# Padding and row layout of the hidden-state tiles and the stage pools, with a new lag and rate for the block sums and a deeper split lookahead in the second FFN matmul

A Trainium2 kernel in Tile, reviewed for correctness before it was run.

## The reference

~~~python
import jax, jax.numpy as jnp
from jax import lax
import numpy as np
D_MODEL = 1024
BATCH = 1
SEQ = 128
DEPTH = 2
DEC_BATCH = 1
DEC_SEQ = 512
PAST_LEN = 128
GRID_W = 64
HEAD_DIM = 64
ATTN_WIDTH = D_MODEL // 2
N_HEADS = ATTN_WIDTH // HEAD_DIM
N_KV_HEADS = 2
GROUP = N_HEADS // N_KV_HEADS
KV_WIDTH = N_KV_HEADS * HEAD_DIM
WINDOW = 128
BLOCK = 128
GM_WIDTH = D_MODEL // 4
GM_HEADS = 4
GM_DIM = GM_WIDTH // GM_HEADS
CHUNK = 128
POOL_WIDTH = D_MODEL // 4
POOL_WINDOWS = (2, 4, 8, 16)
POOL_DIM = POOL_WIDTH // len(POOL_WINDOWS)
MIX_WIDTH = ATTN_WIDTH + GM_WIDTH + POOL_WIDTH
IN_WIDTH = ATTN_WIDTH + 2 * KV_WIDTH + 2 * GM_WIDTH + POOL_WIDTH
SPLITS = (ATTN_WIDTH, ATTN_WIDTH + KV_WIDTH, ATTN_WIDTH + 2 * KV_WIDTH,
          ATTN_WIDTH + 2 * KV_WIDTH + GM_WIDTH, ATTN_WIDTH + 2 * KV_WIDTH + 2 * GM_WIDTH)
D_FF = 2816
N_MOD = 9
EPS = 1e-6
ROPE_BASE = 10000.0
NEG_INF = -1e30
ATTN_SCALE = HEAD_DIM ** -0.5
kernel_name = "hymba_macaron_prefix_dit_step"
def rms_norm(x, g):
    xf = x.astype(jnp.float32)
    y = xf * lax.rsqrt(jnp.mean(xf * xf, axis=-1, keepdims=True) + EPS)
    return (y * g.astype(jnp.float32)).astype(x.dtype)
def adaln(cvec, w_mod_l, b_mod_l):
    m = jax.nn.silu(cvec) @ w_mod_l + b_mod_l
    return m.reshape(cvec.shape[0], N_MOD, D_MODEL)
def modulate(h, mod, j):
    return h * (1 + mod[:, j + 1][:, None, :]) + mod[:, j][:, None, :]
def swiglu(h, w1, w2):
    g, u = jnp.split(h @ w1, 2, axis=-1)
    return (jax.nn.silu(g) * u) @ w2
def ffn_half(x, mod, j, g_pre, g_post, w1, w2):
    h = modulate(rms_norm(x, g_pre), mod, j)
    return x + 0.5 * mod[:, j + 2][:, None, :] * rms_norm(swiglu(h, w1, w2), g_post)
def axial_rope_tables(n_tok):
    rows = n_tok // GRID_W
    t = jnp.arange(rows * GRID_W, dtype=jnp.int32)
    row = (t // GRID_W).astype(jnp.float32)
    col = (t % GRID_W).astype(jnp.float32)
    nf = HEAD_DIM // 4
    inv = ROPE_BASE ** (-jnp.arange(nf, dtype=jnp.float32) / nf)
    ang = jnp.concatenate([row[:, None] * inv, col[:, None] * inv], axis=-1)
    return jnp.cos(ang), jnp.sin(ang)
def apply_axial_rope(x, cos, sin):
    S = x.shape[1]
    nf = HEAD_DIM // 4
    shape = (1, S) + (1,) * (x.ndim - 3) + (nf,)
    out = []
    for a in range(2):
        z = x[..., a * 2 * nf:(a + 1) * 2 * nf]
        z1, z2 = z[..., :nf], z[..., nf:]
        cs = cos[:, a * nf:(a + 1) * nf].reshape(shape).astype(x.dtype)
        sn = sin[:, a * nf:(a + 1) * nf].reshape(shape).astype(x.dtype)
        out += [z1 * cs - z2 * sn, z2 * cs + z1 * sn]
    return jnp.concatenate(out, axis=-1)
def sink_column(sink, lead_shape):
    s = sink.astype(jnp.float32).reshape(N_KV_HEADS, GROUP)[None, :, :, None, None]
    return jnp.broadcast_to(s, lead_shape + (1,))
def project(h, w_in):
    B, S, _ = h.shape
    q, k, v, gu, gv, pl = jnp.split(h @ w_in, SPLITS, axis=-1)
    q = q.reshape(B, S, N_KV_HEADS, GROUP, HEAD_DIM)
    k = k.reshape(B, S, N_KV_HEADS, HEAD_DIM)
    v = v.reshape(B, S, N_KV_HEADS, HEAD_DIM)
    return q, k, v, gu, gv, pl
def context_attention(q, k, v, sink):
    B, S = q.shape[:2]
    nblk = S // BLOCK
    qb = q.reshape(B, nblk, BLOCK, N_KV_HEADS, GROUP, HEAD_DIM).swapaxes(0, 1)
    def one(qblk):
        s = jnp.einsum('bqkgd,bskd->bkgqs', qblk, k).astype(jnp.float32) * ATTN_SCALE
        p = jax.nn.softmax(jnp.concatenate([s, sink_column(sink, s.shape[:-1])], axis=-1), axis=-1)
        return jnp.einsum('bkgqs,bskd->bqkgd', p[..., :-1].astype(v.dtype), v)
    o = lax.map(one, qb)
    return o.swapaxes(0, 1).reshape(B, S, ATTN_WIDTH)
def latent_attention(q, k, v, ck, cv, sink):
    B, S = q.shape[:2]
    nblk = S // BLOCK
    pad = ((0, 0), (BLOCK, BLOCK), (0, 0), (0, 0))
    kp = jnp.pad(k, pad)
    vp = jnp.pad(v, pad)
    qb = q.reshape(B, nblk, BLOCK, N_KV_HEADS, GROUP, HEAD_DIM).swapaxes(0, 1)
    qoff = jnp.arange(BLOCK, dtype=jnp.int32)
    koff = jnp.arange(3 * BLOCK, dtype=jnp.int32)
    n_band = 3 * BLOCK
    def one(args):
        i, qblk = args
        kb = lax.dynamic_slice_in_dim(kp, i * BLOCK, n_band, axis=1)
        vb = lax.dynamic_slice_in_dim(vp, i * BLOCK, n_band, axis=1)
        qpos = i * BLOCK + qoff
        kpos = i * BLOCK - BLOCK + koff
        valid = (kpos[None, :] >= 0) & (kpos[None, :] < S) & (jnp.abs(qpos[:, None] - kpos[None, :]) <= WINDOW)
        s_lat = jnp.einsum('bqkgd,bskd->bkgqs', qblk, kb).astype(jnp.float32) * ATTN_SCALE
        s_lat = jnp.where(valid, s_lat, NEG_INF)
        s_ctx = jnp.einsum('bqkgd,bckd->bkgqc', qblk, ck).astype(jnp.float32) * ATTN_SCALE
        p = jax.nn.softmax(jnp.concatenate([s_lat, s_ctx, sink_column(sink, s_lat.shape[:-1])], axis=-1), axis=-1)
        o = jnp.einsum('bkgqs,bskd->bqkgd', p[..., :n_band].astype(vb.dtype), vb)
        return o + jnp.einsum('bkgqc,bckd->bqkgd', p[..., n_band:-1].astype(cv.dtype), cv)
    o = lax.map(one, (jnp.arange(nblk, dtype=jnp.int32), qb))
    return o.swapaxes(0, 1).reshape(B, S, ATTN_WIDTH)
def chunk_gmlp(u, v, w_s, b_s):
    B, S, _ = v.shape
    n = S // CHUNK
    vh = v.reshape(B, n, CHUNK, GM_HEADS, GM_DIM).astype(jnp.float32)
    vh = (vh * lax.rsqrt(jnp.mean(vh * vh, axis=-1, keepdims=True) + EPS)).astype(v.dtype)
    z = jnp.einsum('hpq,bnqhd->bnphd', w_s, vh) + b_s.T[None, None, :, :, None]
    return u * z.reshape(B, S, GM_WIDTH)
def multiscale_pool(h, w_pool, scale):
    B, S, C = h.shape
    hf = h.astype(jnp.float32)
    cs = jnp.concatenate([jnp.zeros((B, 1, C), jnp.float32), jnp.cumsum(hf, axis=1)], axis=1)
    t = jnp.arange(S, dtype=jnp.int32)
    outs = []
    for g, w in enumerate(POOL_WINDOWS):
        lo = jnp.clip(t - w // 2, 0, S)
        hi = jnp.clip(t + w // 2, 0, S)
        cg = cs[..., g * POOL_DIM:(g + 1) * POOL_DIM]
        mean = (cg[:, hi] - cg[:, lo]) / (hi - lo).astype(jnp.float32)[None, :, None]
        d = (mean - hf[..., g * POOL_DIM:(g + 1) * POOL_DIM]).astype(h.dtype)
        outs.append(d @ w_pool[g])
    return jnp.concatenate(outs, axis=-1) * scale
def merge_heads(attn, gu, gv, pl, w_s, b_s, w_pool, pool_scale, w_out):
    a = chunk_gmlp(gu, gv, w_s, b_s)
    p = multiscale_pool(pl, w_pool, pool_scale)
    return jnp.concatenate([attn, a, p], axis=-1) @ w_out
def setup_inputs(seed: int = 0) -> dict:
    key = jax.random.key(seed)
    ks = jax.random.split(key, 18)
    f = jnp.float32
    nrm = lambda k, shape, s: jax.random.normal(k, shape, f) * s
    return {
        "x_prompt": nrm(ks[0], (BATCH, SEQ, D_MODEL), 1.0),
        "x_sample": nrm(ks[1], (DEC_BATCH, DEC_SEQ, D_MODEL), 1.0),
        "cache_k": nrm(ks[2], (DEC_BATCH, DEPTH, PAST_LEN, N_KV_HEADS, HEAD_DIM), 1.0),
        "cache_v": nrm(ks[3], (DEC_BATCH, DEPTH, PAST_LEN, N_KV_HEADS, HEAD_DIM), 1.0),
        "c": nrm(ks[4], (DEC_BATCH, D_MODEL), 1.0),
        "c_ctx": nrm(ks[5], (D_MODEL,), 1.0),
        "w_mod": nrm(ks[6], (DEPTH, D_MODEL, N_MOD * D_MODEL), 0.5 * D_MODEL ** -0.5),
        "b_mod": nrm(ks[7], (DEPTH, N_MOD * D_MODEL), 0.02),
        "norm_w": 1.0 + nrm(ks[8], (DEPTH, 6, D_MODEL), 0.02),
        "w_in": nrm(ks[9], (DEPTH, D_MODEL, IN_WIDTH), D_MODEL ** -0.5),
        "w_out": nrm(ks[10], (DEPTH, MIX_WIDTH, D_MODEL), MIX_WIDTH ** -0.5),
        "attn_sink": nrm(ks[11], (DEPTH, N_HEADS), 0.5),
        "w_spatial": nrm(ks[12], (DEPTH, GM_HEADS, CHUNK, CHUNK), CHUNK ** -0.5),
        "b_spatial": 1.0 + nrm(ks[13], (DEPTH, GM_HEADS, CHUNK), 0.02),
        "w_pool": nrm(ks[14], (DEPTH, len(POOL_WINDOWS), POOL_DIM, POOL_DIM), POOL_DIM ** -0.5),
        "pool_scale": 1.0 + nrm(ks[15], (DEPTH, POOL_WIDTH), 0.02),
        "ffn_w1": nrm(ks[16], (DEPTH, 2, D_MODEL, 2 * D_FF), D_MODEL ** -0.5),
        "ffn_w2": nrm(ks[17], (DEPTH, 2, D_FF, D_MODEL), D_FF ** -0.5),
    }
def reference(x_prompt, x_sample, cache_k, cache_v, c, c_ctx, w_mod, b_mod, norm_w, w_in, w_out,
              attn_sink, w_spatial, b_spatial, w_pool, pool_scale, ffn_w1, ffn_w2):
    y = x_prompt
    new_k, new_v = [], []
    for l in range(DEPTH):
        mod = adaln(c_ctx[None, :], w_mod[l], b_mod[l])
        y = ffn_half(y, mod, 0, norm_w[l, 0], norm_w[l, 1], ffn_w1[l, 0], ffn_w2[l, 0])
        h = modulate(rms_norm(y, norm_w[l, 2]), mod, 3)
        q, k, v, gu, gv, pl = project(h, w_in[l])
        attn = context_attention(q, k, v, attn_sink[l])
        out = merge_heads(attn, gu, gv, pl, w_spatial[l], b_spatial[l], w_pool[l], pool_scale[l], w_out[l])
        y = y + mod[:, 5][:, None, :] * rms_norm(out, norm_w[l, 3])
        y = ffn_half(y, mod, 6, norm_w[l, 4], norm_w[l, 5], ffn_w1[l, 1], ffn_w2[l, 1])
        new_k.append(k)
        new_v.append(v)
    y_prompt = y
    new_cache_k = jnp.stack(new_k, axis=1)
    new_cache_v = jnp.stack(new_v, axis=1)
    cos, sin = axial_rope_tables(x_sample.shape[1])
    z = x_sample
    for l in range(DEPTH):
        mod = adaln(c, w_mod[l], b_mod[l])
        z = ffn_half(z, mod, 0, norm_w[l, 0], norm_w[l, 1], ffn_w1[l, 0], ffn_w2[l, 0])
        h = modulate(rms_norm(z, norm_w[l, 2]), mod, 3)
        q, k, v, gu, gv, pl = project(h, w_in[l])
        q = apply_axial_rope(q, cos, sin)
        k = apply_axial_rope(k, cos, sin)
        attn = latent_attention(q, k, v, cache_k[:, l], cache_v[:, l], attn_sink[l])
        out = merge_heads(attn, gu, gv, pl, w_spatial[l], b_spatial[l], w_pool[l], pool_scale[l], w_out[l])
        z = z + mod[:, 5][:, None, :] * rms_norm(out, norm_w[l, 3])
        z = ffn_half(z, mod, 6, norm_w[l, 4], norm_w[l, 5], ffn_w1[l, 1], ffn_w2[l, 1])
    y_sample = z
    return (y_prompt, y_sample, new_cache_k, new_cache_v)
_drawn_inputs = setup_inputs
def setup_inputs(seed=0):
    import zlib
    import numpy as np
    out = dict(_drawn_inputs(seed))
    spreads = {}
    factors = {'cache_k': 3.923,
     'cache_v': 3.312,
     'norm_w': 2.7,
     'attn_sink': 8.0,
     'b_spatial': 8.0,
     'pool_scale': 8.0}
    for name, (base, spread) in spreads.items():
        noise = np.random.default_rng([zlib.crc32(name.encode()), seed]).standard_normal(out[name].shape)
        drawn = base * np.exp(spread * noise) if base else spread * noise
        out[name] = __import__('jax').numpy.asarray(drawn.astype(out[name].dtype))
    for name, factor in factors.items():
        out[name] = (out[name] * factor).astype(out[name].dtype)
    return out
~~~

## The kernel before

This version passed the check below.

Parts that the change does not touch are left out, as marked.

~~~python
from contextlib import ExitStack, nullcontext
import numpy as np
import concourse.bass as bass
import concourse.tile as tile
from concourse import mybir
F32 = mybir.dt.float32
F32R = mybir.dt.float32r
BF16 = mybir.dt.bfloat16
AF = mybir.ActivationFunctionType
ALU = mybir.AluOpType
AX = mybir.AxisListType
P = 128
D = 1024
KD = 8
FF = 2816
NF = 22
EPS = 1e-6
NT = 5
CTX = 4
GA = (0, 1)
GB = (2, 3, 4)
WA = 256
WB = 384
NEG = -1e30
OB = {0: (4, 5), 1: (6, 7), 2: (0, 1), 3: (2, 3), 4: (4, 5)}
N_AONLY = (7, 0, 5, 5, 0, 7)
ADA_LAG = 30
ADA_RATE = 0.65
ADA_LATE = {0: (2,), 2: (3,), 3: (4, 5), 5: ()}
ADA_RATE2 = 0.7
BLOCKS = (2, 3, 5)
S_LAG, S_RATE = 30, 0.5
FREE = 1
MISC0 = (8, 9, 10, 11, 0, 1, 2, 3, 4, 5, 6, 7)
TAIL_A, TAIL_B, TAIL = 4, 1, 3
BROW = 98
T_GATE = (3, 1)
T_START, T_GAP, X_AT, B_GAP = 3000, 2000, 0, 500
KEEP_F, KEEP_C = 2, 4
IN_ORDER = ((2, 0, 1), (1, 0, 2))
OUT_ORDER = ([0, 1, 2, 3, 4, 5, 6, 7], [4, 5, 6, 7, 0, 1, 2, 3])
MIX = [
    dict(misc_ctx=(8,), misc_out=(8, 9), skew=2, order=(1, 2, 3, 4), pool_a=0, pool_b=0, pool_o=4, norm="AP",
         skew_b=4),
    dict(misc_ctx=(8,), misc_out=(8, 9), skew=4, order=(1, 3, 2, 4), pool_a=2, pool_b=0, pool_o=2, norm="PP",
         skew_b=2),
]
STG = [
# ... lines 49 to 55 left out
C_ID = 0
C_INVW = 128
C_COS = 132
C_SIN = 388
C_EDGE = 644
C_W = 676
C_ML = 676
C_MR = 804
C_ALL = 932
def const_table():
    t = np.zeros((P, C_ALL), np.float32)
    t[:, C_ID:C_ID + P] = np.eye(P, dtype=np.float32)
    q = np.arange(P)[:, None]
    k = np.arange(P)[None, :]
    t[:, C_ML:C_ML + P] = np.where(k >= q, 0.0, NEG)
    t[:, C_MR:C_MR + P] = np.where(k <= q, 0.0, NEG)
    nf = 16
    inv = np.float32(10000.0) ** (-np.arange(nf, dtype=np.float32) / np.float32(nf))
    for i in range(4):
        pos = i * P + np.arange(P)
        for a, val in enumerate(((pos // 64).astype(np.float32), (pos % 64).astype(np.float32))):
            ang = (val[:, None] * inv).astype(np.float32)
            c, s = np.cos(ang), np.sin(ang)
            b = C_COS + 64 * i + 32 * a
# ... lines 80 to 94 left out
    t[:, C_INVW + 2] = -0.5
    return t
def behind(tc, gen, offset):
    while True:
# ... lines 99 to 106 left out
def run(main, *bgs):
    st = [[g, rate, 0.0, False] for g, rate in bgs]
    for ns in main:
        for b in st:
# ... lines 111 to 119 left out
def beside(main, bg, rate):
    due = 0.0
    for ns in main:
        due += ns * rate
        while bg and due > 0:
            try:
                due -= next(bg)
            except StopIteration:
                bg = None
        yield ns
    if bg:
# ... lines 131 to 138 left out
class Builder:
    def __init__(self, ctx, tc, a, n_stage=6):
# ... lines 141 to 144 left out
        pool = lambda name, bufs, **kw: ctx.enter_context(tc.tile_pool(name=name, bufs=bufs, **kw))
        self.c1 = pool("c1", 1)
        self.rawp = pool("raw", 5)
        self.wp = pool("wsp", 8)
# ... lines 149 to 153 left out
        self.PS = self.psp.tile([P, 4096], F32, name="PS")
# ... lines 155 to 157 left out
        self.xd = [self.drp.tile([P, D], F32, name=f"xd{t}", tag=f"xd{t}") for t in range(NT)]
        self.units = []
        self.plan()
        self.n_dma = 0
        self.n_split = 0
        self.n_use = 0
        self.dmas = []
        self.raws = {}
        self.spl = {}
        self.kept = {}
        self.pins = []
        self.lo_pool = 0
        self.xt = {}
        self.hT = {}
        self.md = {}
        self.rowd = {}
        self.pairs = {}
        self.kept_tmp = {}
    def bank(self, i):
        return self.PS[:, 512 * i:512 * i + 512]
    def rings(self, **kw):
        for k, v in kw.items():
            self.ring[k] = v
            self.turn[k] = 0
    def ps(self, name):
        r = self.ring[name]
        i = self.turn[name] % len(r)
        self.turn[name] += 1
        return self.bank(r[i])
    def half(self, name):
        r = self.ring[name]
        i = r[self.turn[name] % len(r)]
        self.turn[name] += 1
        return self.PS[:, 256 * i:256 * i + 256]
    def plan(self):
        a = self.a
        def ffn(l, i):
# ... lines 195 to 205 left out
            for f in range(na, NF):
                if 3 * l + 2 * i in BLOCKS:
                    for n in range(7):
                        self.units.append((("q", l, i, f, n), None))
                else:
                    f1(f)
# ... lines 212 to 216 left out
        def mix(l):
            for g in range(2):
                for n in IN_ORDER[g]:
                    if g == 1 and n == IN_ORDER[0][-1]:
                        continue
                    for k in range(KD):
                        src = a["w_in"][l, k * P:k * P + P, 512 * n:512 * n + 512]
                        self.units.append((("wi", l, n, k), [(slice(0, P), src)]))
# ... lines 225 to 239 left out
    def _dma(self, i):
        if self.units[i][1] is None:
            self.dmas.append(self.gate_dma)
            return
        t = self.rawp.tile([P, 512], F32, name="raw")
        for sl, src in self.units[i][1]:
# ... lines 246 to 252 left out
    def load_pair(self, l, i, f):
# ... lines 254 to 256 left out
        for part in range(2):
            t = self.tmpp.tile([P, D], F32, name="tmp", tag="tmp")
# ... lines 259 to 261 left out
    def combined(self, l, i, f, n):
# ... lines 263 to 267 left out
        if n == 2:
            sub(q0, r0, q0)
            self.t2 = self.sp.tile([P, 512], F32, name="t2", tag="t2")
# ... lines 271 to 277 left out
    def prefetch(self, upto):
        n = len(self.units)
        upto = min(upto, n - 1)
        while self.n_split <= upto:
            i = self.n_split
            key = self.units[i][0]
            while self.n_dma < n and len(self.raws) < 5:
                self._dma(self.n_dma)
                self.n_dma += 1
            r = self.combined(*key[1:]) if key[0] == "q" else self.raws.pop(i)
            hi = self.wp.tile([P, 512], F32R, name="whi")
            lo = self.wp.tile([P, 512], F32R, name="wlo")
            with self.after(self.ends[0]) if i in range(FREE, 12) else nullcontext():
                self.nc.scalar.activation(hi, r, AF.Copy)
            eng = self.nc.gpsimd if (self.lo_pool and i % self.lo_pool == 0) else self.nc.vector
            eng.tensor_tensor(lo, r, hi.bitcast(F32), ALU.subtract)
            self.spl[i] = (hi, lo)
            self.n_split += 1
    def unit(self, key, keep=False, pin=False):
        if key in self.kept:
            i, w = self.kept.pop(key)
# ... lines 299 to 309 left out
        self.prefetch(min(self.n_use + 5, live + 7))
        return w
    def unpin(self):
        self.pins = []
    def after(self, ins):
        return self.tc.issue_after(ins.ins if hasattr(ins, "ins") else ins)
    def split(self, hi, lo, src, eng=None):
        i0 = self.nc.scalar.activation(hi, src, AF.Copy)
        i1 = (eng or self.nc.vector).tensor_tensor(lo, src, hi.bitcast(F32), ALU.subtract)
        return i0, i1
    def mm(self, out, w, m, start, stop):
        self.nc.tensor.matmul(out, w, m, start=start, stop=stop)
    def rstd(self, ss, add=0.0):
        v = self.stp.tile([P, 1], F32, name="v")
        r = self.stp.tile([P, 1], F32, name="r")
        self.nc.gpsimd.tensor_scalar(v, ss, add, EPS, ALU.add, ALU.add)
        self.nc.gpsimd.tensor_tensor(r, v, self.mhalf, ALU.pow)
        return r
    def setup(self):
        nc, a, c1 = self.nc, self.a, self.c1
        ct = c1.tile([P, C_W], F32, name="ct")
        cc = c1.tile([P, 2, KD], F32, name="cc")
        nc.sync.dma_start(cc[:, 0, :], a["c"].rearrange("b (p k) -> p (b k)", k=KD))
        nc.sync.dma_start(cc[:, 1, :], a["c_ctx"].rearrange("(p k) -> p k", k=KD))
        nc.sync.dma_start(ct[:, 0:C_COS], a["consts"][:, 0:C_COS])
        self.ident = ct[:, C_ID:C_ID + P]
        self.mhalf = ct[:, C_INVW + 2:C_INVW + 3]
        self.ct = ct
        self.identr = c1.tile([P, P], F32R, name="identr")
        nc.vector.tensor_copy(self.identr, self.ident)
        bf = c1.tile([P, 3, P], BF16, name="bf")
        nc.vector.tensor_copy(bf[:, 0, :], self.ident)
        self.bf = bf
        self.identb, self.maskL, self.maskR = bf[:, 0, :], bf[:, 1, :], bf[:, 2, :]
        self.ones = c1.tile([P, P], F32, name="ones")
        nc.vector.memset(self.ones, 1.0)
        self.cc = c1.tile([P, 2, KD], F32, name="ccs")
        nc.scalar.activation(self.cc, cc, AF.Silu)
        self.selc = c1.tile([P, 2], F32, name="selc")
    def setup_late(self):
        nc, a = self.nc, self.a
        mk = self.c1.tile([P, 2, P], F32, name="mk")
        nc.sync.dma_start(mk, a["consts"][:, C_ML:C_ALL].rearrange("p (a b) -> p a b", a=2))
        nc.sync.dma_start(self.ct[:, C_COS:C_W], a["consts"][:, C_COS:C_W])
        nc.vector.tensor_copy(self.bf[:, 1:3, :], mk)
        self.jk = mk.rearrange("p a b -> p (a b)").bitcast(BF16)
    def rows(self, n):
        l, sub = divmod(n, 3)
        r = [("G", n, l, 3 * sub + 2, 2 * sub + 1, 1.0 if sub == 1 else 0.5)]
        if n + 1 < self.n_stage:
            l, sub = divmod(n + 1, 3)
            r += [("S", n, l, 3 * sub + 1, 2 * sub, 1.0), ("T", n, l, 3 * sub, 0, 1.0)]
        return r
    def ada(self, rows, wt, at):
        nc, a = self.nc, self.a
        for kind, n, l, j, idx, scale in rows:
# ... lines 366 to 369 left out
            accs = [at(s) for s in range(2)]
            src = a["w_mod"][l, :, cols].rearrange("(p k) n -> p k n", k=KD)
            for k in range(KD):
                w = wt()
                with self.after(self.gate_dma):
                    nc.sync.dma_start(w, src[:, k, :])
                yield 300
                for s in range(2):
                    prev = wb if k == 0 else accs[s]
                    with self.after(self.gate):
                        nc.vector.scalar_tensor_tensor(accs[s], w, self.cc[:, s, k:k + 1], prev, ALU.mult, ALU.add)
                    yield 1150
# ... lines 382 to 398 left out
            dst = self.drp.tile([2, D], F32, name=f"row{kind}{n}", tag=f"row{kind}{n}")
# ... lines 400 to 402 left out
    def load_md(self, kind, n):
        if (kind, n) not in self.rowd:
            return
        for s in range(2):
            t = self.mdp.tile([P, D], F32, name=f"md{kind}{s}", tag=f"md{kind}")
            self.nc.sync.dma_start(t, self.rowd[kind, n][s:s + 1, :].partition_broadcast(P))
            self.md[kind, s] = t
    def load_x(self, s, t):
        x = self.xp.tile([P, D], F32, name="x", tag="x")
        if s <= 0:
            src = self.a["x_prompt"][0] if t == CTX else self.a["x_sample"][0, t * P:t * P + P, :]
        else:
            src = self.xd[t]
        self.nc.sync.dma_start(x, src)
        self.xt[t] = x
    def new_h(self, g):
        w = (WA, WB + 2)[g]
        return tuple(self.c1.tile([P, KD, w], F32R, name=f"h{g}{n}", tag=f"h{g}{n}") for n in ("hi", "lo"))
    def hcol(self, t):
        g = 0 if t in GA else 1
        return g, P * (t - (GA, GB)[g][0])
    def bnd_steps(self, s, t, post, pre):
        nc = self.nc
        st = 1 if t == CTX else 0
        x = self.xt[t]
        tmp = self.tmpp.tile([P, D], F32, name="tmp", tag="tmp")
        halves = [slice(0, 512), slice(512, 1024)]
        if post:
            ss = self.stp.tile([P, 2], F32, name="ss")
            for h, hs in enumerate(halves):
                nc.scalar.activation(self.jk, self.o[t][h], AF.Square, scale=1.0 / 32, accum_out=ss[:, h:h + 1])
                nc.vector.tensor_tensor(tmp[:, hs], self.o[t][h], self.md["G", st][:, hs], ALU.mult)
            r = self.rstd(ss[:, 0:1], ss[:, 1:2])
            yield
            yield
            if not pre:
                y = self.a["y_prompt"][0] if t == CTX else self.a["y_sample"][0, t * P:t * P + P, :]
                for hs in halves:
                    nc.vector.scalar_tensor_tensor(x[:, hs], tmp[:, hs], r, x[:, hs], ALU.mult, ALU.add)
                    nc.sync.dma_start(y[:, hs], x[:, hs])
                return
            nc.vector.scalar_tensor_tensor(x, tmp, r, x, ALU.mult, ALU.add)
            yield
        ss = self.stp.tile([P, 1], F32, name="ss1")
        nc.scalar.activation(tmp, x, AF.Square, scale=1.0 / 32, accum_out=ss)
        if post:
            nc.scalar.dma_start(self.xd[t], x)
        r = self.rstd(ss)
# ... lines 451 to 456 left out
        g, c0 = self.hcol(t)
        hi, lo = self.hT[g]
        blocks = t in GB and post and s + 1 in BLOCKS
        for h in range(2):
            ps = self.ps("trA") if t in GA else self.bank(OB[t][h]) if post else self.ps("trB")
            for k in range(4):
                nc.tensor.transpose(ps[:, P * k:P * k + P], tmp[:, 512 * h + P * k:512 * h + P * k + P], self.ident)
            ks = slice(4 * h, 4 * h + 4)
            self.split(hi[:, ks, c0:c0 + P], lo[:, ks, c0:c0 + P], ps.rearrange("p (k q) -> p k q", k=4))
            if blocks and h == 0:
                nc.scalar.activation(tmp[:, 0:512], ps, AF.Copy)
            elif blocks:
                nc.vector.tensor_tensor(tmp[:, 512:D], tmp[:, 0:512], ps, ALU.add)
                self.kept_tmp[t] = tmp
            yield
    def boundary(self, s, tiles, post, pre, cost, skew=3):
        if pre:
            self.hT[0 if tiles[0] in GA else 1] = self.new_h(0 if tiles[0] in GA else 1)
        gens = [self.bnd_steps(s, t, post, pre) for t in tiles]
        w = 0
        done = [False] * len(gens)
        while not all(done):
            for i, g in enumerate(gens):
                if not done[i] and w >= skew * i:
                    try:
                        next(g)
                    except StopIteration:
                        done[i] = True
            w += 1
            yield cost
    def ffn1(self, l, i, fs, groups, keep=(), late=0):
        nc = self.nc
        wid = {0: WA, 1: WB + 2 if late else WB}
        for f in fs:
            for part in range(2):
                if groups != (0,):
                    banks = {g: self.ps("acc")[:, 0:wid[g]] for g in groups}
                elif part == 0:
                    pair = self.ps("acc")
                    banks = {0: pair[:, 0:WA]}
                else:
                    banks = {0: pair[:, WA:2 * WA]}
                if part == 0:
                    gb = banks
                else:
                    ub = banks
                for half in range(2):
                    hi, lo = self.unit(("w1", l, i, f, part, half), f in keep)
                    for k4 in range(4):
                        k = 4 * half + k4
                        ks = slice(P * k4, P * k4 + P)
                        for w, hs, first, last in ((hi, 0, k == 0, False), (hi, 1, False, False), (lo, 0, False, k == KD - 1)):
                            for g in groups:
                                self.mm(banks[g], w[:, ks], self.hT[g][hs][:, k, 0:wid[g]], first, last)
                        yield sum(wid[g] / 2.4 + 2 for g in groups) * 3
                    if part == 1 and half == 0:
                        if late == 2:
                            tb = self.stp.tile([P, 2], F32, name="tb")
                            nc.vector.tensor_copy(tb[:, 0:1], gb[1][:, WB:WB + 1])
                            nc.scalar.activation(self.act[f, 0], self.act[f, 0], AF.Silu, bias=tb[:, 0:1])
                        elif late == 1:
                            nc.scalar.activation(self.act[f, 0], gb[0], AF.Copy)
                        else:
                            for g in groups:
                                nc.scalar.activation(self.act[f, g], gb[g], AF.Silu)
            if late == 1:
                nc.scalar.activation(self.act[f, 1][:, 0:WA], ub[0], AF.Copy)
                continue
            if late == 2:
                nc.vector.tensor_copy(tb[:, 1:2], ub[1][:, WB:WB + 1])
                nc.vector.scalar_tensor_tensor(self.act[f, 0], self.act[f, 1][:, 0:WA], tb[:, 1:2], self.act[f, 0], ALU.add, ALU.mult)
                nc.scalar.activation(self.act[f, 1], gb[1][:, 0:WB], AF.Silu)
            for g in groups:
                a = self.act[f, g]
                self.gate = nc.vector.tensor_tensor(a, a, ub[g][:, 0:(WA, WB)[g]], ALU.mult)
    def sums(self):
        nc = self.nc
        k1, k2 = slice(0, 4), slice(4, 8)
        x0, x1 = (v.bitcast(F32) for v in self.hT[0])
        sub = lambda o, x, y, op=ALU.subtract: nc.vector.tensor_tensor(o, x, y, op)
        for t in GB:
# ... lines 538 to 540 left out
            if t == CTX:
                self.split(self.SZ[0][:, :, xs], self.SZ[1][:, :, xs], b)
                return
            self.split(self.S1[0][:, :, xs], self.S1[1][:, :, xs], b)
            yield 700
# ... lines 546 to 556 left out
    def sum_in_place(self):
# ... lines 558 to 560 left out
        c = self.xp.tile([P, D], F32, name="s3", tag="x").rearrange("p (k q) -> p k q", k=4)
# ... lines 562 to 566 left out
    def ffn1_blocks(self, l, i, fs):
        nc = self.nc
        add = lambda o, x, y, op=ALU.add: nc.vector.tensor_tensor(o, x, y, op)
        W = WB
        h0, h1 = self.hT[0], self.hT[1]
        lo4, hi4 = range(4), range(4, 8)
        for f in fs:
            x, y = self.act[f, 0], self.act[f, 1]
            yx, yz = y[:, 0:WA], y[:, WA:W]
            tmp = self.xp.tile([P, D], F32, name="uv", tag="x")
# ... lines 577 to 612 left out
            self.gate = add(y, y, u, ALU.mult)
    def mm_tok(self, key, tiles, order, stat, late=0, tail=1):
        n = len(order)
        self.o = getattr(self, "o", {})
        for t in tiles:
            self.o[t] = [self.bank(b) for b in OB[t]]
        def unit_mm(ci, nn, w, ts):
            sh, sl = stat(order[ci])
            for t in ts:
                i = tiles.index(t)
                cs = slice(P * i, P * i + P)
                ps = self.o[t][nn]
                self.mm(ps, sh[:, cs], w[0], ci == 0, False)
                self.mm(ps, sh[:, cs], w[1], False, False)
                self.mm(ps, sl[:, cs], w[0], False, ci == n - 1)
        ci = 0
        held = []
        keep = lambda cj: tiles == GA and cj >= n - KEEP_C
        while ci < n:
            if ci < late:
                for nn in range(2):
                    w = self.unit(key(order[ci], nn), keep(ci), True)
                    held.append((ci, nn, w))
                    unit_mm(ci, nn, w, tiles[:-1])
                    yield 650 * (len(tiles) - 1)
                if ci == late - 1:
                    for h in held:
                        unit_mm(*h, tiles[-1:])
                        yield 650
                    self.unpin()
            elif ci == n - tail:
                ws = [(cj, nn, self.unit(key(order[cj], nn), keep(cj), True)) for cj in range(ci, n) for nn in range(2)]
                for t in tiles:
                    for nn in range(2):
                        for h in ws:
# ... lines 648 to 650 left out
                self.unpin()
                return
            else:
                for nn in range(2):
                    w = self.unit(key(order[ci], nn), keep(ci))
                    unit_mm(ci, nn, w, tiles)
                    yield 650 * len(tiles)
            ci += 1
    def ffn2(self, l, i, g, last=False):
        wid = (WA, WB)[g]
        sp = {}
        order = list(range(NF))
        if g:
            order = order[NF - KEEP_C:] + order[:NF - KEEP_C]
        def ensure(f):
            while len(sp) <= min(f, NF - 1):
                q = order[len(sp)]
                hi = self.asp.tile([P, WB], F32R, name="ahi")
                a = self.act[q, g]
                if len(sp):
                    lo = self.ap.tile([P, wid], F32, name="alo", tag=f"act{g}{order[len(sp) - 1]}").bitcast(F32R)
                else:
                    lo = self.asp.tile([P, WB], F32R, name="ahi")[:, 0:wid]
                self.nc.scalar.activation(hi[:, 0:wid], a, AF.Copy)
                self.nc.vector.tensor_tensor(lo, a, hi[:, 0:wid].bitcast(F32), ALU.subtract)
                sp[q] = (hi, lo)
        def stat(f):
            ensure(order.index(f) + 1)
            return sp[f]
        ensure(0)
        yield from self.mm_tok(lambda c, n: ("w2", l, i, c, n), (GA, GB)[g], order, stat, late=1 if g else 0, tail=(TAIL_A, TAIL_B, TAIL)[g + last])
    def mix_const(self, l):
        nc, a, mp = self.nc, self.a, self.mp
        ns = mp.tile([P, 8], F32, name="nsink")
        nc.sync.dma_start(ns, a["attn_sink"][l:l + 1, :].partition_broadcast(P))
        nc.vector.tensor_scalar(ns, ns, -1.0, 1.0, ALU.mult, ALU.mult)
        self.nsink = ns
        bs = mp.tile([P, 4], F32, name="bs")
        nc.sync.dma_start(bs, a["b_spatial"][l].rearrange("h p -> p h"))
        self.bs = bs
        sc = mp.tile([P, 2], F32, name="psc")
        nc.sync.dma_start(sc, a["pool_scale"][l].rearrange("(c p) -> p c", p=P))
        self.psc = sc
        self.wsT = [mp.tile([P, 4, P], F32R, name=f"wsT{n}") for n in range(2)]
        self.wpl = [mp.tile([P, 2, P], F32R, name=f"wpl{n}") for n in range(2)]
        self.kk = [mp.tile([P, 2, 640], F32R, name=f"kk{n}") for n in range(2)]
        self.kc = [mp.tile([P, 2, P], F32R, name=f"kc{n}") for n in range(2)]
        self.V = [mp.tile([P, 5, P], F32R, name=f"V{n}") for n in range(2)]
        self.Vc = [mp.tile([P, P], F32R, name=f"Vc{n}") for n in range(2)]
        self.gu = mp.tile([P, 3, 256], F32, name="gu", tag="gu")
        self.vh = mp.tile([P, 3, 256], F32, name="vh", tag="vh")
        self.qT = {}
        self.xpad = None
    def mix_prep(self, l):
        nc, a, mp = self.nc, self.a, self.mp
        w = self.tmpp.tile([P, D], F32, name="tmp", tag="tmp")
# ... lines 707 to 726 left out
    def kv_prep(self, kv, pos, kk, V):
        nc, mp = self.nc, self.mp
        kd = [mp.tile([P, 2, 2, 64], F32R, name=f"kd{n}", tag=f"kd{n}") for n in range(2)]
        ksrc = kv[:, 0:P].rearrange("p (g d) -> p g d", g=2)
        self.split(kd[0], kd[1], ksrc.unsqueeze(2).to_broadcast([P, 2, 2, 64]))
        if pos is None:
            vh, vl = V[0], V[1]
        else:
            vh, vl = V[0][:, pos, :], V[1][:, pos, :]
        self.split(vh, vl, kv[:, P:2 * P])
        yield 1200
        c0 = 0 if pos is None else P * pos
        for n in range(2):
            pk = self.half("misc")
# ... lines 741 to 764 left out
    def inproj(self, l, g, n):
# ... lines 766 to 778 left out
        for i, t in enumerate(tiles):
            ps = pss[i]
            if n == 1:
                kv = mp.tile([P, 256], F32, name="kv", tag="kv", bufs=3)
# ... lines 783 to 785 left out
            elif n == 2:
                nc.scalar.activation(self.vh[:, i, :], ps[:, 0:256], AF.Copy)
                pl = mp.tile([P, 256], F32, name="pl", tag="pl", bufs=2)
                nc.vector.tensor_copy(pl, ps[:, 256:512])
                tasks.append(self.pl_task(t, pl))
            else:
                qf = mp.tile([P, 512], F32, name="qf", tag="qf", bufs=3)
# ... lines 793 to 797 left out
    def k_task(self, l, t, kv):
# ... lines 799 to 803 left out
        else:
            kt = self.mp.tile([P, 256], F32, name="kt", tag="kt")
# ... lines 806 to 808 left out
    def q_task(self, t, qf):
        nc = self.nc
        if t != CTX:
            tt = self.tmpp.tile([P, D], F32, name="tmp", tag="tmp")
            self.rope(qf, qf, t, 8, tt[:, 0:512], tt[:, 512:1024], nc.gpsimd)
            yield 2500
        qs = self.mp.tile([P, 8, 2, 64], F32R, name="qs", tag="qs")
        self.split(qs[:, :, 0, :], qs[:, :, 1, :], qf.rearrange("p (h d) -> p h d", h=8))
        yield 1200
        qT = self.mp.tile([P, 8, P], F32R, name="qT", tag="qT", bufs=4)
# ... lines 819 to 827 left out
    def pl_task(self, t, pl):
        nc = self.nc
        if self.xpad is None:
            self.xpad = []
            for ch in range(2):
                x = self.mdp.tile([P, D], F32, name=f"xpad{ch}", tag="mdT")
# ... lines 834 to 844 left out
    def gmlp_task(self, g):
# ... lines 846 to 849 left out
        rs = self.mp.tile([P, 12], F32, name="grs", tag="grs")
        sq, hi, lo = (self.xp.tile([P, D], F32, name=f"vhs{n}", tag="x") for n in range(3))
# ... lines 852 to 888 left out
    def pool_task(self):
# ... lines 890 to 892 left out
        for ch in range(2):
            x = self.xpad[ch]
            sA, sB = (self.mdp.tile([P, D], F32, name=n, tag="mdS") for n in ("sA", "sB"))
# ... lines 896 to 912 left out
            dh, dl = (self.mp.tile([P, 656], F32R, name=f"d{n}", tag=("gu", "vh")[n]) for n in range(2))
# ... lines 914 to 928 left out
    def att_unit(self, t, h0, nh):
# ... lines 930 to 938 left out
        if t == CTX:
            S = self.ps("S").rearrange("p (h n) -> p h n", h=nh)
        else:
            b = self.ring["S"][self.turn["S"] % len(self.ring["S"])]
            self.turn["S"] += nh
            S = self.PS[:, 512 * b:512 * (b + nh)].rearrange("p (h n) -> p h n", h=nh)[:, :, 0:n]
# ... lines 945 to 952 left out
        st = mp.tile([P, 6, 4], F32, name="ast", tag="ast", bufs=3)
# ... lines 954 to 958 left out
        pt = self.tmpp.tile([P, D], F32, name="pt", tag="tmp")
# ... lines 960 to 969 left out
        PT = {}
        w = P * nh
        per = 512 // w
        for c0 in range(0, nch, per):
# ... lines 974 to 978 left out
            th = mp.tile([P, 512], F32R, name="th", tag="th", bufs=4)
            tl = mp.tile([P, 512], F32R, name="tl", tag="tl", bufs=4)
# ... lines 981 to 999 left out
    def scale(self, eng, x, r):
        if eng == "A":
            self.nc.scalar.activation(x, x, AF.Copy, scale=r)
        else:
            (self.nc.gpsimd if eng == "P" else self.nc.vector).tensor_scalar(x, x, r, 1.0, ALU.mult, ALU.mult)
    def attention(self, tiles, cost, skew):
        units = [(t, h, 4 if t == CTX else 2) for t in tiles for h in range(0, 8, 4 if t == CTX else 2)]
        live = []
# ... lines 1008 to 1018 left out
    def first_rows(self):
# ... lines 1020 to 1023 left out
        with self.tc.tile_pool(name="st0", bufs=1, reuse_waits="tile") as sp:
            w0 = [sp.tile([P, KD, wq], F32, name=f"w0{h}") for h in range(nq)]
            g = sp.tile([P, D], F32, name="g0")
            mhl = sp.tile([P, D], F32, name="mhl")
            self.gemv_const(sp.tile([P, 256], F32, name="cst"), sp.tile([P, 256], F32R, name="sel"))
            gr = sp.tile([P, D], F32, name="gr")
# ... lines 1030 to 1035 left out
            for s in range(2):
                self.md["S", s] = self.mdp.tile([P, D], F32, name=f"mdS{s}", tag="mdS")
# ... lines 1038 to 1048 left out
            for t in GA:
                tmp[t] = self.tmpp.tile([P, D], F32, name="tmp", tag="tmp")
                ss = self.stp.tile([P, 1], F32, name="ss1")
# ... lines 1052 to 1087 left out
    def gemv(self, ps, k, w):
        c = k % 4
        o = ps[32 * c:32 * c + 32, :]
        self.nc.tensor.matmul(o, self.cst[:, k, :], w, start=k < 4, stop=k >= 4, tile_position=(0, 32 * c))
    def spread(self, ps, mhl, parts=None):
        self.nc.scalar.activation(mhl[0:BROW, :], ps[0:BROW, :], AF.Copy)
        r = slice(0, BROW + 1)
# ... lines 1095 to 1105 left out
    def first_late(self):
        nc, a = self.nc, self.a
        self.rings(r1=(2, 3))
        for s in range(2):
            self.md["T", s] = self.mdp.tile([P, D], F32, name=f"mdT{s}", tag="mdT")
        self.gemv_const(self.asp.tile([P, WB], F32R, name="ahi")[:, 0:256].bitcast(F32), self.asp.tile([P, WB], F32R, name="ahi")[:, 0:256])
        mhl = self.accsp.tile([P, D], F32, name="acc0")
        with self.after(self.first):
            nc.sync.dma_start(mhl[BROW:BROW + 1, :], a["b_mod"][0:1, 0:D])
        yield T_START
        for n in range(2):
            hs = slice(512 * n, 512 * n + 512)
            src = a["w_mod"][0, :, hs].rearrange("(p k) n -> p k n", k=KD)
            ps = self.ps("r0")
            for q in range(4):
                w = self.wmp.tile([P, D], F32, name="wmt").rearrange("p (k n) -> p k n", k=2)
                with self.after(self.dmas[T_GATE[0] + T_GATE[1] * (4 * n + q)]):
                    nc.sync.dma_start(w, src[:, 2 * q:2 * q + 2, :])
                for k in range(2):
                    with self.after(self.last_tr):
                        self.gemv(ps, 2 * q + k, w[:, k, :])
                yield T_GAP
            hl = self.accsp.tile([P, D], F32, name="acc1").bitcast(F32R)
            for s, p2 in self.spread(ps, mhl[:, hs], (hl[:, 0:512], hl[:, 512:D])):
                nc.scalar.activation(self.md["T", s][:, hs], p2, AF.Copy)
            if n == X_AT:
                with self.after(self.dmas[T_GATE[0] + T_GATE[1] * (4 * n + 3)]):
                    for t in GB:
                        self.load_x(0, t)
        yield from self.gated(self.boundary(0, GB, False, True, B_GAP))
        ps = self.ps("trB")[:, 0:2 * KD]
        for k in range(KD):
            nc.tensor.transpose(ps[:, 2 * k:2 * k + 2], self.md["T", 0][0:2, P * k:P * k + P], self.ident[0:2, 0:2])
        col = self.asp.tile([P, WB], F32R, name="ahi")[:, 0:2 * KD].bitcast(F32).rearrange("p (k q) -> p k q", k=KD)
        nc.vector.tensor_copy(col, ps.rearrange("p (k q) -> p k q", k=KD))
        hi, lo = self.hT[1]
        self.split(hi[:, :, WB:WB + 2], lo[:, :, WB:WB + 2], col)
        self.tcol = col
    def finish_first(self):
        nc = self.nc
        col = self.tcol
        hi, lo = self.hT[0]
        for b in (0, 4):
            tmp = self.tmpp.tile([P, D], F32, name="tmp", tag="tmp").rearrange("p (k q) -> p k q", k=4)
# ... lines 1150 to 1152 left out
    def gated(self, gen):
        while True:
            with self.after(self.ends[0]), self.after(self.ends[1]):
                try:
                    v = next(gen)
                except StopIteration:
                    return
            yield v
    def build(self):
# ... lines 1162 to 1165 left out
            l, sub = divmod(s, 3)
            if sub == 1:
                pend = self.mix_stage(s, l, pend)
            else:
                pend = self.ffn_stage(s, l, sub // 2, pend)
        drain(pend)
    def ffn_stage(self, s, l, i, pend):
        tc = self.tc
        last = s == self.n_stage - 1
        q = STG[s]
        na = N_AONLY[s]
        fk = list(range(max(0, na - KEEP_F), na))
        early = list(range(max(0, na - KEEP_F)))
        block = lambda pool, name: lambda *n: pool.tile([P, D], F32, name=name + "".join(map(str, n)))
        rows = [sum([self.rows(n) for n in ns if n < self.n_stage], []) for ns in ({0: (0, 1)}.get(s, ()), ADA_LATE[s])]
        with tc.tile_pool(name="actp", bufs=1, reuse_waits="tile") as ap, ExitStack() as late:
            self.ap = ap
            def pools():
                self.asp, self.wmp, self.accsp = (late.enter_context(tc.tile_pool(name=n, bufs=b, reuse_waits="tile"))
                                                  for n, b in (("asp", 4), ("wmp", 3), ("accsp", 1)))
            if s not in BLOCKS:
                pools()
            self.act = {(f, g): ap.tile([P, w], F32, name=f"act{f}", tag=f"act{g}{f}") for f in range(NF) for g, w in enumerate((WA, WB))}
            self.lo_pool = q["pool"]
            if s:
                drain(pend)
            self.rings(acc=(6, 7) if s else (4, 5, 6, 7), trA=(6, 7))
            run(self.ffn1(l, i, range(na), (0,), fk, 0 if s else 1), (pend, 1.0))
            drain(pend)
            if s == 0:
                self.finish_first()
            self.lo_pool = 0
            self.rings(acc=(0, 1, 2, 3), ada=(4,))
            if s in BLOCKS:
                with tc.tile_pool(name="sp", bufs=2, reuse_waits="tile") as sp:
                    self.sp = sp
                    self.SZ = [sp.tile([P, 4, 2 * WA + P], F32R, name=f"sz{n}", bufs=1) for n in range(2)]
                    self.S1 = [self.mdp.tile([P, D], F32, name=f"s1{n}", tag="mdG").bitcast(F32R).rearrange("p (k q) -> p k q", k=4) for n in range(2)]
                    bg = behind(tc, self.sums(), S_LAG)
                    run(self.ffn1(l, i, fk + early[:-1], (1,)), (bg, S_RATE))
                    drain(bg)
                    self.load_pair(l, i, na)
# ... lines 1208 to 1213 left out
            ada = lambda rows: behind(tc, self.ada(rows, block(self.wmp, "wmt"), block(self.accsp, "acc")), ADA_LAG)
            if s not in BLOCKS:
                bg = ada(rows[0])
                run(self.ffn1(l, i, fk + early, (1,), late=0 if s else 2))
                for f in range(na, NF):
                    run(self.ffn1(l, i, (f,), (0, 1)), (bg, ADA_RATE))
                drain(bg)
            with self.after(self.gate_dma):
                if s == 0:
                    self.setup_late()
# ... lines 1224 to 1232 left out
            for t in (3, 4):
                self.load_x(s, t)
            return self.boundary(s, GB, True, not last, 1, q["skew_b"])
    def second_pass(self, s, last, mm, bg=None):
        q = STG[s]
        if bg:
            mm = beside(mm, bg, ADA_RATE2)
        b = self.boundary(s, GA, True, not last, 1, q["skew_a"])
        next(b)
        next(b)
# ... lines 1243 to 1247 left out
    def mix_stage(self, s, l, pend):
        tc = self.tc
        last = s == self.n_stage - 1
        with tc.tile_pool(name="mixp", bufs=1, reuse_waits="tile") as mp:
# ... lines 1252 to 1295 left out
_INS = ["x_prompt", "x_sample", "cache_k", "cache_v", "c", "c_ctx", "w_mod", "b_mod", "norm_w", "w_in", "w_out",
        "attn_sink", "w_spatial", "b_spatial", "w_pool", "pool_scale", "ffn_w1", "ffn_w2"]
_OUTS = [("y_prompt", (1, 128, 1024)), ("y_sample", (1, 512, 1024)),
         ("new_cache_k", (1, 2, 128, 2, 64)), ("new_cache_v", (1, 2, 128, 2, 64))]
def build(inputs, n_stage=6):
# ... lines 1301 to 1303 left out
    for name in _INS + ["consts"]:
        v = const_table() if name == "consts" else np.ascontiguousarray(inputs[name])
        arrays[f"in_{name}"] = v
        args[name] = nc.dram_tensor(f"in_{name}", v.shape, F32, kind="ExternalInput").ap()
    for name, shape in _OUTS:
        args[name] = nc.dram_tensor(f"out_{name}", shape, F32, kind="ExternalOutput").ap()
# ... lines 1310 to 1318 left out
~~~

## The change

The change tunes layout and scheduling without touching the arithmetic. The hidden-state tiles become flat buffers, and those of group 1 are evenly sized with rows 384 columns wide, or 386 only in the first stage where two extra columns are carried. Small spacer tiles move the following tiles and pools to other addresses. The block sums are pushed further behind the main matmul stream, and ffn2 splits its activations two steps ahead instead of one, so that the tensor engine waits less often.

~~~diff
--- before.py
+++ after.py
@@ -28,9 +28,9 @@
 ADA_RATE = 0.65
 ADA_LATE = {0: (2,), 2: (3,), 3: (4, 5), 5: ()}
 ADA_RATE2 = 0.7
 BLOCKS = (2, 3, 5)
-S_LAG, S_RATE = 30, 0.5
+S_LAG, S_RATE = 400, 0.45
 FREE = 1
 MISC0 = (8, 9, 10, 11, 0, 1, 2, 3, 4, 5, 6, 7)
 TAIL_A, TAIL_B, TAIL = 4, 1, 3
 BROW = 98
@@ -171,8 +171,9 @@
         self.hT = {}
         self.md = {}
         self.rowd = {}
         self.pairs = {}
+        self.gap = None
         self.kept_tmp = {}
     def bank(self, i):
         return self.PS[:, 512 * i:512 * i + 512]
     def rings(self, **kw):
@@ -345,8 +346,9 @@
         nc.vector.memset(self.ones, 1.0)
         self.cc = c1.tile([P, 2, KD], F32, name="ccs")
         nc.scalar.activation(self.cc, cc, AF.Silu)
         self.selc = c1.tile([P, 2], F32, name="selc")
+        c1.tile([P, 16], F32, name="gap")
     def setup_late(self):
         nc, a = self.nc, self.a
         mk = self.c1.tile([P, 2, P], F32, name="mk")
         nc.sync.dma_start(mk, a["consts"][:, C_ML:C_ALL].rearrange("p (a b) -> p a b", a=2))
@@ -414,11 +416,14 @@
         else:
             src = self.xd[t]
         self.nc.sync.dma_start(x, src)
         self.xt[t] = x
-    def new_h(self, g):
-        w = (WA, WB + 2)[g]
-        return tuple(self.c1.tile([P, KD, w], F32R, name=f"h{g}{n}", tag=f"h{g}{n}") for n in ("hi", "lo"))
+    def new_h(self, g, late=False):
+        w = (WA, WB + 2 * late)[g]
+        if g == 1 and self.gap is None:
+            self.gap = self.c1.tile([P, 16], F32, name="gap1")
+        flat = [self.c1.tile([P, KD * (WA, WB + 4)[g]], F32R, name=f"h{g}{n}", tag=f"h{g}{n}") for n in ("hi", "lo")]
+        return tuple(v[:, 0:KD * w].rearrange("p (k q) -> p k q", k=KD) for v in flat)
     def hcol(self, t):
         g = 0 if t in GA else 1
         return g, P * (t - (GA, GB)[g][0])
     def bnd_steps(self, s, t, post, pre):
@@ -470,9 +475,10 @@
                 self.kept_tmp[t] = tmp
             yield
     def boundary(self, s, tiles, post, pre, cost, skew=3):
         if pre:
-            self.hT[0 if tiles[0] in GA else 1] = self.new_h(0 if tiles[0] in GA else 1)
+            g = 0 if tiles[0] in GA else 1
+            self.hT[g] = self.new_h(g, not post)
         gens = [self.bnd_steps(s, t, post, pre) for t in tiles]
         w = 0
         done = [False] * len(gens)
         while not all(done):
@@ -674,9 +680,9 @@
                 self.nc.scalar.activation(hi[:, 0:wid], a, AF.Copy)
                 self.nc.vector.tensor_tensor(lo, a, hi[:, 0:wid].bitcast(F32), ALU.subtract)
                 sp[q] = (hi, lo)
         def stat(f):
-            ensure(order.index(f) + 1)
+            ensure(order.index(f) + 2)
             return sp[f]
         ensure(0)
         yield from self.mm_tok(lambda c, n: ("w2", l, i, c, n), (GA, GB)[g], order, stat, late=1 if g else 0, tail=(TAIL_A, TAIL_B, TAIL)[g + last])
     def mix_const(self, l):
@@ -1177,10 +1183,11 @@
         fk = list(range(max(0, na - KEEP_F), na))
         early = list(range(max(0, na - KEEP_F)))
         block = lambda pool, name: lambda *n: pool.tile([P, D], F32, name=name + "".join(map(str, n)))
         rows = [sum([self.rows(n) for n in ns if n < self.n_stage], []) for ns in ({0: (0, 1)}.get(s, ()), ADA_LATE[s])]
-        with tc.tile_pool(name="actp", bufs=1, reuse_waits="tile") as ap, ExitStack() as late:
+        with tc.tile_pool(name="gap", bufs=1, reuse_waits="tile") as gp, tc.tile_pool(name="actp", bufs=1, reuse_waits="tile") as ap, ExitStack() as late:
             self.ap = ap
+            gp.tile([P, 16], F32, name="gap2")
             def pools():
                 self.asp, self.wmp, self.accsp = (late.enter_context(tc.tile_pool(name=n, bufs=b, reuse_waits="tile"))
                                                   for n, b in (("asp", 4), ("wmp", 3), ("accsp", 1)))
             if s not in BLOCKS:
~~~

## The check

The check is the build for the chip, then a run in the instruction-level simulator with its race detector on. The run must end, and the outputs must be finite and agree with the reference within bounds. The ways it can end:

A. it passes
B. a data race: two accesses to the same memory (SBUF, PSUM or DRAM) that nothing orders, a PSUM bank conflict among them
C. a semaphore race: a wait that different increments can meet, or an increment or clear that is not ordered with a wait and can change what the wait sees
D. deadlock or hang: instructions wait on each other for ever, whether the build finds the cycle, the simulator stops, or the run times out
E. NaN or inf turns up in an output or on the way
F. wrong values: finite, but they differ from the reference by more than the check allows
G. a read of memory that was never written or still holds another tile's data, or an access out of bounds
H. the build refuses the kernel: no space, an operand or instruction that the hardware rules do not allow, or a check of the builder such as low-precision accumulation
I. the chip stops the program with an error

## The review, before the run

**Split lookahead in `ffn2`.** This is the change most able to block. `asp` has 4 slots of tag `ahi`. The order of first writes is hi0, lo0, hi1, hi2, hi3 and so on, since only the first `lo` uses `ahi`.
- With `ensure(order.index(f) + 2)`, step 0 fills exactly four slots: hi0, lo0, hi1, hi2.
- Step 1 asks for hi3 and needs hi0's slot. Step 2 asks for hi4 and needs lo0's. Step i ≥ 3 asks for hi(i+2) and needs hi(i-2)'s. In each case the readers are matmuls of a step already traced.
- For `late=1`, step 0 runs the first two tiles and then the held third tile before step 1 calls `stat`. hi0 and lo0 therefore have no reader after hi3 asks for a slot.
- For `TAIL_A = 4`, steps 18 to 21 are revisited per tile, so hi18 to hi21 must all live at once. hi20 takes hi16's slot and hi21 takes hi17's; both are finished. Four live tiles fit four slots. `TAIL = 3` is easier.
- The next pass starts with hi0, lo0, hi1, hi2 in the slots of hi18 to hi21, after the first pass has been traced to its end.

**`alo` slots.** `tag=f"act{g}{order[len(sp) - 1]}"` reuses the previous activation's slot. The last readers of that activation are its own two split instructions, traced one turn earlier. Every `act` tile is written by `ffn1` or `ffn1_blocks` before `ffn2` starts, so reading two ahead is not early.

**Hidden-state width.** `new_h(g, not post)` gives 386 columns only for `boundary(0, GB, False, True, B_GAP)`.
- That is the only visible case that writes `hi[:, :, WB:WB + 2]`, and the only stage that runs `ffn1` with `late=2` and reads `WB + 2` columns.
- Later stages read `0:WB` from rows of 384. `hcol` gives at most column 256 plus 128, which is 384.
- Group 0 keeps 256 columns, and the default `late=False` does not change it.
- The flat tile has 8 × 388 = 3104 elements against views of 3088 or 3072, so nothing runs out of bounds. The 16 or 32 spare elements sit at the end of the flat tile and are never read.
- The view is an access pattern instead of a tile. Slicing, `bitcast` and `rearrange` on such views are already used elsewhere, for example `mk.rearrange(...).bitcast(BF16)`.
- One tag with one slot still orders each new tile behind all readers of the old one.

**`S_LAG`, `S_RATE`.** They change priority and pacing only. `drain(bg)` finishes the sums before the block matmuls are traced, so data dependences from `SZ`, `S1` and the kept `tmp` tiles still hold. First writes within a tag stay in code order. The earliest unissued instruction can then always get its slot, provided the last access to each displaced tile is traced before it, so more lag costs time but makes no cycle.

**Spacer tiles.** These deserve the least trust. `gap`, `gap1` and `gap2` are never written, so they never claim a slot at a first write. They matter only through the size their pool reserves.
- Nothing reads them, so uninitialised memory is not a concern.
- The open question is whether the builder accepts releasing a tile with no accessor. `gap2` is made afresh in every FFN stage, and its bytes are reused by the mix pool.
- With 32-byte rounding, the visible `c1` tiles before `gap` sum to 4672 bytes, and 64 more gives 4736, which is 37 × 128. The sizes look chosen against real addresses, which suggests the reservation works.

**Space.** Growth is 64 bytes on each of the two h1 tiles plus three spacers, about 320 bytes per partition. SBUF is well filled: activations alone take 22 × 640 × 4 = 56320 bytes. Pool sizes are partly hidden, so a refusal for space cannot be excluded, but the increment is tiny.

**Numerics and PSUM.** Operand values, accumulation order and bank assignments are unchanged. Bank widths for `late` are as before. Semaphores are all generated by the framework.

Chances: A 0.77, B 0.04, C 0.01, D 0.06, E 0.01, F 0.02, G 0.02, H 0.06, I 0.01.

Forecast: A

## The result

The version passed the check. It also gave the right result on a Trainium2 chip.

## Which parts matter

Each of these was run through the same check:

- the change without its part at lines 32 to 32 (from `S_LAG, S_RATE = 30, 0.5`) of the kernel before: passed the check
- the change without its part at lines 678 to 1183 (from `ensure(order.index(f) + 1)`) of the kernel before: passed the check

## Why

The evidence is one passing run of the whole change, a right result on a Trainium2 chip, and two passing runs with a part left out. No earlier failing try is shown. The reasons below therefore come from the code, and every slip named is not run.

**Split lookahead.** `ensure(order.index(f) + 2)` fills the four `ahi` slots at step 0: hi0, lo0, hi1, hi2.
- Step 1 first writes hi3, which takes hi0's slot. Step 2 first writes hi4, which takes lo0's. From step 3 on, step i writes hi(i+2) into the slot of hi(i-2).
- In code order, each of these first writes stands after the last matmul that reads the old tile. For this tag the waiter is later than its holder, so these slots do not block a run in code order.
- With `late=1`, the held third tile's matmuls of step 0 are traced inside the branch `if ci == late - 1:`, before step 1 calls `stat`.
- With `TAIL_A` of 4, hi18 to hi21 must stay live together, and they fill the four slots exactly.

A lookahead of 3 would ask for hi3 at step 0, ahead of the matmuls that read hi0 and lo0. A tail of 5 would need five live tiles in four slots. Either slip loses the code-order guarantee. Whether a cycle would follow is not settled, because ready work may be reordered.

**The `alo` tiles.** The tag `act{g}{order[len(sp) - 1]}` reuses the previous activation's slot. That activation's two split instructions are traced one turn earlier, so running further ahead does not overtake a reader. The run without the part from `ensure(order.index(f) + 1)` to line 1183 also passed, so both lookaheads hold; that run left out `gap2` as well.

**Row width of the hidden state.** `self.new_h(g, not post)` gives 386 columns for the visible call `self.boundary(0, GB, False, True, B_GAP)`.
- In the printed code, only after it are the columns `hi[:, :, WB:WB + 2]` written, and only the first stage reads `WB + 2` columns through `late=0 if s else 2`.
- Later stages, where printed, read `0:WB` from rows of 384. `hcol` yields at most 256, plus 128 is 384.
- The flat tile holds 8 × 388 = 3104 elements, and the views take 3088 or 3072 from its start.

Had the condition been inverted, the first stage would have addressed columns 384 and 385 of a 384-wide view. Had the flat size been `KD * WB`, the 386-wide view would have run past it.

**Reuse of the hidden tiles.** The tags `h1hi` and `h1lo` are unchanged and sit in a pool with one slot per tag. A new tile's first write waits for the old tile's readers, exactly as before.

**Lag and rate of the sums.** `drain(bg)` stands before the block matmuls, so every sum of `bg` is traced before them. The values change placement, not data dependences. The check passes with 30 and 0.5 and with 400 and 0.45.

**Spacers.** `gap`, `gap1` and `gap2` are never written or read. The pass shows that the builder accepts tiles without an accessor and that the rest still fits.

**Not settled.** No run leaves out `new_h`, `gap` or `gap1`, and `gap2` was left out only together with the deeper lookahead. No run shows whether the spacers really shift later addresses, or whether any part saves time.

## On a chip

The Trainium skill, page "PSUM — Partial Sum Buffer", says PSUM data and `has_written` bits persist from the previous kernel in the same process. The visible accumulation groups begin with `start` set, and the stated right result on a Trainium2 chip covers the run that was made; nothing shown covers speed.

## The review in hindsight

The forecast was right. The deciding step was counting the four `ahi` slots by step and finding that "the readers are matmuls of a step already traced", including the exact fit of `TAIL_A = 4`. The general form of that argument, "The earliest unissued instruction can then always get its slot", was also applied to the larger lag, and the run with the old lag agrees that the setting does not decide the outcome.

The width argument was closed by lines too: the visible `post=False` call for group B, the write of the two extra columns, and the `late=2` read all belong to the first stage.

The spacers were rightly named as the place of least trust, since no visible line says how an unwritten tile is released. The passing build shows that such tiles are accepted. The inference that "the reservation works" from a sum of 37 × 128 bytes remains unproved: a pass does not show at which addresses the later tiles lie.

## What to carry to other kernels

When a lookahead grows by one, list the tiles that share the tag, assign slots in order of first write, and check that each new first write stands after the last reader of the tile it displaces. Do the count again for the prologue and for a tail that revisits several steps, because those can hold the most tiles at once. When a buffer's row width becomes conditional, match every reader and writer of the extra columns to the one call that sets the condition.
